# A change to a kernel

A Trainium2 kernel in Tile. Each change is traced through the code before it is run; then its result is given, and at the end why.

## The reference

~~~python
import numpy as np
def setup_inputs():
    batch, seq, dim = 32, 1024, 2048
    return {
        "grad_output": np.random.randn(batch, seq, dim).astype(np.float32),
    }
def reference(grad_output: np.ndarray) -> np.ndarray:
    return np.sum(grad_output, axis=(0, 1)).astype(np.float32)
import numpy as _np_drawn
_drawn = setup_inputs
def setup_inputs():
    _np_drawn.random.seed(23049383)
    return _drawn()
~~~

## The kernel

This version passes the check below.

~~~python
from contextlib import ExitStack
import concourse.bass as bass
import concourse.tile as tile
from concourse import mybir
from concourse._compat import with_exitstack
P = 128
X = 128
ROWS = 8
RING = 3
FOLDS = (3, 3, 3)
PAIR = 2
SINGLE = (2, 1)
PLACES = (0, 3, 8, 11, 6, 13, 14)
N = 512
PART = (256, 128, 128)
@with_exitstack
def kernel_body(
    ctx: ExitStack,
    tc: tile.TileContext,
    grad_output: bass.AP,
    out: bass.AP,
):
    nc = tc.nc
    fp32 = mybir.dt.float32
    D = out.shape[-1]
    flat = grad_output.rearrange("b s d -> (b s) d")
    R = flat.shape[0]
    G = P // 4
    W = ROWS * D
    tail_rows = sum(FOLDS) + PAIR + sum(SINGLE) + 1
    n_bulk = R // P // ROWS - (1 + tail_rows) // ROWS
    c1 = 2 * N
    ends = [c1]
    for c in PART:
        ends.append(ends[-1] + 2 * c)
    assert R % (P * ROWS) == 0 and tail_rows == 2 * ROWS - 1 and n_bulk % RING == 0
    assert D == ends[-1] and PART[1] == PART[2] == X and PART[0] % X == 0
    add = mybir.AluOpType.add
    def sb(name, cols):
        return nc.alloc_sbuf_tensor(name, [P, cols], fp32).ap()
    def ps(name):
        return nc.alloc_psum_tensor(name, [P, N], fp32).ap()
    ring = sb("ring", RING * W)
    sumrow = sb("sumrow", D)
    ones = sb("ones", P)
    zero = sb("zero", N)
    warm = sb("warm", 8)
    res1 = ring[:, (n_bulk - 1) % RING * W :][:, :N]
    res = ring[:, (n_bulk - 1) % RING * W + N :][:, : D - c1]
    acc1, acc2, acc3, acc4 = ps("acc1"), ps("acc2"), ps("acc3"), ps("acc4")
    sem = nc.alloc_semaphore
    full = [sem(f"full{s}") for s in range(RING)]
    fold_in = [sem(f"fold_in{k}") for k in range(len(FOLDS))]
    pair_in, paired = sem("pair_in"), sem("paired")
    summed, moved = sem("summed"), sem("moved")
    single_in = [sem(f"single_in{k}") for k in range(len(SINGLE))]
    part_in = [sem(f"part_in{k}") for k in range(4)]
    part_done = [sem(f"part_done{k}") for k in range(4)]
    left_res, right_res = sem("left_res"), sem("right_res")
    cons, folded, free, taken = sem("cons"), sem("folded"), sem("free"), sem("taken")
    stored, warm_in, first_in = sem("stored"), sem("warm_in"), sem("first_in")
    def wait(engine, semaphore, value):
        engine.wait_ge(semaphore, value).then_inc(semaphore, -value)
    def slot(s, r0, r1):
        return ring[:, s * W + r0 * D : s * W + r1 * D]
    row = 0
    def load(dst, m, semaphore):
        nonlocal row
        src = flat[row : row + m * P]
        row += m * P
        if m > 1:
            src = src.rearrange("(p m) d -> p (m d)", p=P)
        return nc.sync.dma_start(out=dst, in_=src).then_inc(semaphore, 16)
    tc.no_tile_sem_insts.add(load(sumrow[:], 1, first_in).ins.name)
    for i in range(RING):
        tc.no_tile_sem_insts.add(load(slot(i, 0, ROWS), ROWS, full[i]).ins.name)
    tc.close()
    tc.compile()
    for i in range(RING, n_bulk):
        nc.sync.wait_ge(free, i - RING + 2)
        load(slot(i % RING, 0, ROWS), ROWS, full[i % RING])
    sizes = FOLDS + (PAIR,) + SINGLE
    tail = []
    for k, semaphore in enumerate(fold_in + [pair_in] + single_in):
        s, q = divmod(PLACES[k], ROWS)
        if q == 0:
            nc.sync.wait_ge(free, n_bulk - RING + 2 + s)
        s = (n_bulk + s) % RING
        assert q + sizes[k] <= ROWS
        load(slot(s, q, q + sizes[k]), sizes[k], semaphore)
        tail.append(slot(s, q, q + sizes[k]))
    s, q = divmod(PLACES[-1], ROWS)
    last = slot((n_bulk + s) % RING, q, q + 1)
    for semaphore, c0, c in zip(part_in, [0] + ends, ends):
        nc.sync.dma_start(out=last[:, c0:c], in_=flat[row:, c0:c]).then_inc(semaphore, 16)
    wait(nc.sync, free, 1 + n_bulk)
    nc.vector.memset(ones[:], 1.0).then_inc(warm_in, 1)
    nc.vector.memset(zero[:], 0.0).then_inc(cons, 1)
    def fold(rows, m):
        while m > 2:
            h = m // 2
            nc.vector.tensor_tensor(
                out=rows[:, : h * D], in0=rows[:, : h * D],
                in1=rows[:, (m - h) * D : m * D], op=add,
            )
            nc.vector.drain()
            m -= h
        wait(nc.vector, taken, 1)
        nc.vector.tensor_tensor(
            out=sumrow[:], in0=rows[:, :D], in1=rows[:, D : 2 * D], op=add
        ).then_inc(folded, 1)
    wait(nc.vector, first_in, 16)
    nc.vector.sem_inc(folded, 1)
    with nc.vector.Fori(0, n_bulk // RING):
        for s in range(RING):
            wait(nc.vector, full[s], 16)
            fold(slot(s, 0, ROWS), ROWS)
    for k, rows in enumerate(tail[: len(FOLDS)]):
        wait(nc.vector, fold_in[k], 16)
        fold(rows, FOLDS[k])
    pair = tail[len(FOLDS)]
    wait(nc.vector, pair_in, 16)
    nc.vector.tensor_tensor(
        out=pair[:, :D], in0=pair[:, :D], in1=pair[:, D:], op=add
    ).then_inc(paired, 1)
    wait(nc.vector, taken, 1)
    wait(nc.vector, summed, 1)
    c = PART[0]
    for sums in acc3, acc4:
        nc.vector.tensor_copy(
            out=sums[: 2 * G, :X], in_=acc2[: 2 * G, c : c + X]
        ).then_inc(moved, 1)
        c += X
    wait(nc.tensor, cons, 1)
    for sums, m in (acc1, P), (acc2, 2 * G):
        nc.tensor.matmul(
            sums[:m, :], lhsT=ones[:, :m], rhs=zero[:, :], start=True, stop=False,
            skip_group_check=True,
        )
    def matmul(sums, g, rhs, stop=False):
        return nc.tensor.matmul(
            sums[g * G : (g + 1) * G, :], lhsT=ones[:, :G], rhs=rhs, start=False,
            stop=stop, tile_position=(0, g * G), skip_group_check=True,
        )
    def sum_row(row):
        for h in range(2):
            matmul(acc1, 2 + h, row[:, h * N : (h + 1) * N])
        halves = row[:, c1:].rearrange("p (k h x) -> p h k x", h=2, x=X)
        for h in range(2):
            ins = matmul(acc2, h, halves[:, h, :, :])
        return ins
    def filler(sums):
        nc.tensor.matmul(
            sums[:, :], lhsT=ones[:], rhs=zero[:], start=True, stop=False,
            skip_group_check=True,
        )
    with nc.tensor.Fori(0, 1 + n_bulk):
        wait(nc.tensor, folded, 1)
        nc.tensor.sem_inc(free, 1)
        sum_row(sumrow).then_inc(taken, 1)
    with nc.tensor.Fori(0, len(FOLDS)):
        for sums in acc3, acc4, acc3:
            filler(sums)
        wait(nc.tensor, folded, 1)
        sum_row(sumrow).then_inc(taken, 1)
    wait(nc.tensor, single_in[0], 16)
    for q in range(SINGLE[0]):
        sum_row(tail[-2][:, q * D : (q + 1) * D])
    wait(nc.tensor, paired, 1)
    sum_row(pair[:, :D])
    wait(nc.tensor, single_in[1], 16)
    sum_row(tail[-1]).then_inc(summed, 1)
    wait(nc.tensor, part_in[0], 16)
    for h in range(2):
        ins = matmul(acc1, 2 + h, last[:, h * N : (h + 1) * N], stop=True)
    ins.then_inc(part_done[0], 1)
    wait(nc.tensor, moved, 2)
    halves = last[:, c1:].rearrange("p (k h x) -> p h k x", h=2, x=X)
    k0 = 0
    for k, sums in enumerate((acc2, acc3, acc4)):
        k1 = k0 + PART[k] // X
        wait(nc.tensor, part_in[1 + k], 16)
        for h in range(2):
            ins = matmul(sums[:, : PART[k]], h, halves[:, h, k0:k1, :], stop=True)
        ins.then_inc(part_done[1 + k], 2)
        k0 = k1
    wait(nc.scalar, warm_in, 1)
    nc.scalar.copy(out=warm[:], in_=ones[:, :8])
    wait(nc.scalar, part_done[0], 1)
    nc.scalar.copy(out=res1[2 * G :, :], in_=acc1[2 * G :, :]).then_inc(left_res, 1)
    halves = res[:1, :].rearrange("p (k h x) -> p h k x", h=2, x=X)
    k0 = 0
    for k, sums in enumerate((acc2, acc3, acc4)):
        k1 = k0 + PART[k] // X
        for h, (engine, copy) in enumerate(
            ((nc.vector, nc.vector.tensor_copy), (nc.scalar, nc.scalar.copy))
        ):
            wait(engine, part_done[1 + k], 1)
            copy(
                out=halves[:, h, k0:k1, :],
                in_=sums[h * G : h * G + 1, : PART[k]].rearrange("p (k x) -> p k x", x=X),
            ).then_inc(right_res, 1)
        k0 = k1
    wait(nc.sync, left_res, 1)
    nc.sync.dma_start(
        out=out[:c1].rearrange("(g x) -> g x", x=N), in_=res1[2 * G :: G, :]
    ).then_inc(stored, 16)
    wait(nc.sync, right_res, 6)
    nc.sync.dma_start(
        out=out[c1:].rearrange("(g x) -> g x", g=1), in_=res[:1, :]
    ).then_inc(stored, 16)
    wait(nc.sync, stored, 32)
_INS = ['grad_output']
_OUTS = [((2048,), 'float32')]
def kernel(**inputs):
    import numpy as _np
    import concourse.bacc as _bacc
    import concourse.tile as _tile
    from concourse import mybir as _mybir
    from concourse.bass_utils import run_bass_kernel_spmd as _run
    nc = _bacc.Bacc("TRN2", target_bir_lowering=False, num_devices=1)
    arrays, args = {}, []
    for name in _INS:
        a = _np.ascontiguousarray(inputs[name])
        if a.dtype.kind in "iu":
            a = a.astype(_np.int64)
        arrays[f"in_{name}_dram"] = a
        args.append(nc.dram_tensor(f"in_{name}_dram", a.shape, _mybir.dt.from_np(a.dtype), kind="ExternalInput").ap())
    for i, (shape, dtype) in enumerate(_OUTS):
        dt = _mybir.dt.from_np(_np.dtype(dtype))
        args.append(nc.dram_tensor(f"out_{i}_dram", shape, dt, kind="ExternalOutput").ap())
    with _tile.TileContext(nc) as tc:
        kernel_body(tc, *args)
    r = _run(nc, [arrays], core_ids=[0])
    got = tuple(r.results[0][f"out_{i}_dram"] for i in range(len(_OUTS)))
    return got[0]
~~~

## The check

Each version is built for the chip and then run in the instruction-level simulator with its race detector on. The run must end, and the outputs must be finite and agree with the reference within bounds. A version can fail by a data race, a semaphore race, a deadlock, NaN or inf, wrong values, a read of memory that it has not written, or a refusal by the build. The simulator fills memory that was never written with NaN and refuses most reads of bytes that still belong to an earlier tile. Tile gives a tile its slot at its first write; tiles of one tag take their slots in the order in which the code first writes them, while other ready work may be reordered; a deadlock over slots is found when the kernel is built.

## Change 1, to the kernel above

~~~diff
--- before.py
+++ after.py
@@ -126,11 +126,9 @@
     wait(nc.vector, taken, 1)
     wait(nc.vector, summed, 1)
     c = PART[0]
-    for sums in acc3, acc4:
-        nc.vector.tensor_copy(
-            out=sums[: 2 * G, :X], in_=acc2[: 2 * G, c : c + X]
-        ).then_inc(moved, 1)
-        c += X
+    nc.vector.tensor_copy(
+        out=acc3[: 2 * G, :X], in_=acc2[: 2 * G, c : c + X]
+    ).then_inc(moved, 1)
     wait(nc.tensor, cons, 1)
     for sums, m in (acc1, P), (acc2, 2 * G):
         nc.tensor.matmul(
@@ -169,7 +167,7 @@
     wait(nc.tensor, paired, 1)
     sum_row(pair[:, :D])
     wait(nc.tensor, single_in[1], 16)
-    sum_row(tail[-1]).then_inc(summed, 1)
+    sum_row(tail[-1]).then_inc(summed, 2)
     wait(nc.tensor, part_in[0], 16)
     for h in range(2):
         ins = matmul(acc1, 2 + h, last[:, h * N : (h + 1) * N], stop=True)
@@ -186,6 +184,11 @@
         k0 = k1
     wait(nc.scalar, warm_in, 1)
     nc.scalar.copy(out=warm[:], in_=ones[:, :8])
+    wait(nc.scalar, summed, 1)
+    c += X
+    nc.scalar.copy(
+        out=acc4[: 2 * G, :X], in_=acc2[: 2 * G, c : c + X]
+    ).then_inc(moved, 1)
     wait(nc.scalar, part_done[0], 1)
     nc.scalar.copy(out=res1[2 * G :, :], in_=acc1[2 * G :, :]).then_inc(left_res, 1)
     halves = res[:1, :].rearrange("p (k h x) -> p h k x", h=2, x=X)
~~~

### Trace

1. The diff, hunk by hunk.
   - Hunk 1: the Vector loop over acc3 and acc4 becomes one copy, `acc3[: 2 * G, :X]` from `acc2[: 2 * G, c : c + X]`, with one `moved` increment.
   - Hunk 2: the last `sum_row(tail[-1])` now increments `summed` by 2.
   - Hunk 3: ScalarE gains `wait(nc.scalar, summed, 1)`, `c += X`, and a copy of `acc2[: 2 * G, c : c + X]` into `acc4[: 2 * G, :X]` that increments `moved` by 1.

2. The column index. Is `c` still 256 when the ScalarE text runs? Hunk 1 leaves `c = PART[0]`, which is 256. Between there and the new `c += X`, the code defines `matmul`, `sum_row` and `filler`, and runs loops over `k`, `q`, `h`, `sums` and `m`; none assigns `c`. It becomes 384, so ScalarE copies columns 384 to 511 and VectorE copies columns 256 to 383. These are the same sources and targets as the old loop, so the values asked for are unchanged.

3. Operand legality. G is 32, so each copy covers partitions 0 to 63 and 128 fp32 columns. `alloc_psum_tensor(name, [P, N], fp32)` with N = 512 fills 2 KiB, one bank each. A ScalarE read from PSUM and a 4-byte write to PSUM are permitted, and the shapes [64, 128] match. `.copy` on ScalarE with fp32 needs no new buffer. This item closes.

4. The count of `summed`. One matmul, the last of `sum_row(tail[-1])`, raises it from 0 to 2. Each consumer executes `wait_ge(summed, 1).then_inc(summed, -1)`. If VectorE takes first, the value is 1, and ScalarE still passes. The opposite order behaves alike, and the value ends at 0. Can one decrement make the other miss? No: 2 minus 1 still satisfies `>= 1`. The final copies use the same shape on `part_done[1 + k]`, raised by 2 with two waits of 1. There is one producer increment, so no different increments compete for a wait.

5. The count of `moved`. VectorE adds 1 and ScalarE adds 1, and TensorE executes `wait(nc.tensor, moved, 2)`. Only the sum 2 passes, so both copies are complete before TensorE writes acc2, acc3 or acc4 again. No other instruction touches `moved`.

6. Could the new ScalarE wait form a cycle? ScalarE's stream is: wait `warm_in`, warm copy, wait `summed`, copy to acc4, wait `part_done[0]`. TensorE reaches the `summed` producer after `folded`, `paired` and `single_in`, none of which ScalarE supplies. After that TensorE does acc1 work, raises `part_done[0]`, then waits for `moved`. ScalarE supplies `moved` before it waits for `part_done[0]`. The chain runs forward, so it ends.

7. Writes into acc4. The fillers write `acc3, acc4, acc3` for three trips of the `Fori`, all earlier in TensorE's stream than the `summed` increment. The PSUM page of the Trainium skill states that MATMULs complete in program order, so the semaphore covers the acc4 fillers. The fillers also leave the written-bits set on the whole bank, so the later `start=False` matmuls add to the ScalarE data as they would have added to VectorE data.

8. Are the copies disjoint in PSUM from what TensorE does meanwhile? After `summed`, TensorE does `matmul(acc1, 2 + h, ...)`, which writes only acc1, partitions 64 to 127. That is another bank from acc2, acc3 and acc4. It closes against both copies.

9. Next, the copies against each other. Their outputs lie in acc3 and acc4, two banks. Their inputs are both in acc2: VectorE reads partitions 0 to 63, columns 256 to 383; ScalarE reads partitions 0 to 63, columns 384 to 511. The bytes are disjoint, but the bank is one, and quadrants 0 and 1 are read by both. What orders these reads? VectorE waits for `taken`, then for `summed`. ScalarE waits for `summed` alone. The single increment by 2 releases both, and no semaphore runs from either copy to the other; `moved` is consumed only by TensorE.

10. Could VectorE be held until ScalarE is done by some other wait? `taken` is raised at the last fold's `sum_row`, in the final trip of the second `Fori`, before `single_in` and `paired`; VectorE's earlier tail work, the pair add, is itself a producer of `paired`, which TensorE needs before `summed`. So VectorE is already waiting at `summed` by then or nearly so. ScalarE has been idle there since its warm copy. Both start together and stream 128 columns out of the same bank.

11. Does a read against a read count? The Trainium skill's PSUM page says that two engines on the same bank and 32-partition quadrant at once raise PSUM_COLLISION, reads against reads included and disjoint columns included, and that colliding reads return wrong data. The earlier final copies escape this: VectorE reads partition 0 and ScalarE reads partition 32 of `sums`, two different quadrants, which the same page calls clean. The changed pair does not have that separation.

12. Later places. The left result copy on ScalarE reads acc1 after `part_done[0]`, whose producer is TensorE in order. ScalarE takes the acc4 copy first, which only delays it. The final reads of acc4 by VectorE come after `moved` and `part_done[3]`, so ScalarE's write is ordered before them.

13. Weighing. Indices, semaphore counts, progress and write ordering all hold. The one fault is the unordered pair of reads on acc2 in quadrants 0 and 1, released by the same increment. The remaining doubt is whether the race detector treats two reads as a bank conflict. The forecast is a PSUM bank conflict between the VectorE copy and the ScalarE copy out of acc2.

Verdict before the run: it fails with a data race (chance of passing: 22 in 100).

### Result

The version failed with a data race.

~~~text
PsumBankConflict: PSUM bank conflict (core 0): DVE READ(acc2) and the earlier Activation READ(acc2) both use PSUM bank 1, partitions 0-31, and nothing orders them: the earlier instruction is Activation instruction #2 and engine DVE is only synchronized with Activation instructions through #0.
Prior Instruction I-272 : ACT TensorCopy out=[dt.float32@acc4_set:[[512, 64], [1, 128]]] in=[dt.float32@acc2_set+384:[[512, 64], [1, 128]]]  update:S[moved]++1
Current Instruction I-205 : DVE TensorCopy out=[dt.float32@acc3_set:[[512, 64], [1, 128]]] in=[dt.float32@acc2_set+256:[[512, 64], [1, 128]]]  update:S[moved]++1
~~~

## Trying a fix

Step 9 found this fault. In the message, I-272 is ScalarE's copy into acc4 and I-205 VectorE's copy into acc3, both reading acc2, bank 1, partitions 0-31. A repair can order them; `moved`, already raised by VectorE's copy on completion, can do it.

~~~diff
--- before.py
+++ after.py
@@ -186,4 +186,5 @@
     nc.scalar.copy(out=warm[:], in_=ones[:, :8])
     wait(nc.scalar, summed, 1)
+    nc.scalar.wait_ge(moved, 1)
     c += X
     nc.scalar.copy(
~~~

ScalarE now starts its acc2 read only after VectorE's copy has completed and raised `moved` to 1. The new wait takes nothing, so ScalarE's own increment still brings `moved` to 2 for TensorE, whose decrement follows both copies. VectorE's copy needs nothing from ScalarE, so no cycle forms, and `summed` still drains to 0. The remaining risk is a semaphore race over the shared `moved`, but its second increment comes after the new wait. Chance of passing: 93 in 100.

The patched version passed the check.

The run confirms that ordering the two copies removes the reported conflict and brings no semaphore race or deadlock; the patched version was not run on a chip. The patch cures the fault, and `wait_ge(moved, 1)` adds the one order that was missing. It gives up the overlap of the two copies, while the split across VectorE and ScalarE stays.

## Why change 1 failed

Two engines may not be in one PSUM bank and 32-partition quadrant at once, reads against reads and disjoint columns included; the Trainium skill's PSUM page gives the rule. In the passing kernel one engine's queue made both copies.

A chip would meet this fault if the copies overlap, which one release for both makes likely: the page reports PSUM_COLLISION and wrong data for colliding reads. This version on a chip: not run.

The trace in hindsight. The forecast was right. Step 9 decided it, and step 11 supplied the rule for reads against reads. The result settles the doubt left in step 13: the detector does treat two reads as a bank conflict. Step 10's "Both start together" is likely but was not needed, since the message rests on missing order alone.

To carry over. When a PSUM access moves to another engine, check whether it shares a bank and 32-partition quadrant with an access of a different engine, reads and disjoint columns included, and whether semaphores order one after the other.
